# A change to a kernel

A Trainium2 kernel in raw Bass for eight cores. Each change is traced through the code before it is run; then its result is given, and at the end why.

## The inputs

From the reference program:

~~~python
D_MODEL = 1024
BATCH = 2
SEQ = 8192
DEPTH = 2
D_MIX = D_MODEL
HEAD_DIM = 64
N_HEADS = 8
N_KV_HEADS = 2
Q_PER_KV = N_HEADS // N_KV_HEADS
D_ATTN = N_HEADS * HEAD_DIM
D_KV = N_KV_HEADS * HEAD_DIM
WINDOW = 128
BLOCK = 128
N_GM_GROUPS = 8
GM_GROUP_DIM = 64
D_GM = N_GM_GROUPS * GM_GROUP_DIM
CHUNK = 128
D_IN = D_ATTN + 2 * D_KV + D_ATTN + 3 * D_GM
EPS = 1e-6
NEG_INF = -1e30
def setup_inputs(seed: int = 0) -> dict:
    key = jax.random.key(seed)
    ks = jax.random.split(key, 12)
    f32 = jnp.float32
    x = jax.random.normal(ks[0], (BATCH, SEQ, D_MODEL), f32)
    c = jax.random.normal(ks[1], (BATCH, D_MODEL), f32)
    w_ada = jax.random.normal(ks[2], (DEPTH, D_MODEL, 3 * D_MODEL), f32) * D_MODEL ** -0.5
    b_ada = jax.random.normal(ks[3], (DEPTH, 3 * D_MODEL), f32) * 0.02
    norm_gain = 1.0 + 0.01 * jax.random.normal(ks[4], (DEPTH, D_MODEL), f32)
    w_in = jax.random.normal(ks[5], (DEPTH, D_MODEL, D_IN), f32) * D_MODEL ** -0.5
    q_gain = 1.0 + 0.01 * jax.random.normal(ks[6], (DEPTH, HEAD_DIM), f32)
    k_gain = 1.0 + 0.01 * jax.random.normal(ks[7], (DEPTH, HEAD_DIM), f32)
    sink = jax.random.normal(ks[8], (DEPTH, N_HEADS), f32) * 0.5
    w_s = jax.random.normal(ks[9], (DEPTH, N_GM_GROUPS, CHUNK, CHUNK), f32) * (0.5 * CHUNK ** -0.5)
    b_s = 1.0 + 0.01 * jax.random.normal(ks[10], (DEPTH, N_GM_GROUPS, CHUNK), f32)
    w_out = jax.random.normal(ks[11], (DEPTH, D_MIX, D_MODEL), f32) * D_MIX ** -0.5
    return {"x": x, "c": c, "w_ada": w_ada, "b_ada": b_ada, "norm_gain": norm_gain,
            "w_in": w_in, "q_gain": q_gain, "k_gain": k_gain, "sink": sink,
            "w_s": w_s, "b_s": b_s, "w_out": w_out}
~~~

## The kernel

This version passes the check below. Parts that the changes do not touch are left out, as marked.

~~~python
import contextlib
import numpy as np
import ml_dtypes
import concourse.bass as bass
import concourse.mybir as mybir
from concourse.bass_utils import run_bass_kernel_spmd
F32 = mybir.dt.float32
BF16 = mybir.dt.bfloat16
AF = mybir.ActivationFunctionType
ALU = mybir.AluOpType
AX = mybir.AxisListType
D = 1024
SEQ = 8192
NCORES = 8
DEPTH = 2
# ... lines 16 to 22 left out
SECS = {"ga": (0, 512), "gg": (512, 512), "u": (1024, 512), "kv": (1536, 256), "vg": (1792, 512), "q": (2304, 512)}
class Queue:
# ... lines 25 to 27 left out
    def wait_ge(self, sem, value):
        if self.passed.get(sem, 0) < value:
            self.h.wait_ge(sem, value)
            self.passed[sem] = value
class Unit:
    def __init__(self, u, blocks, before):
        self.u, self.blocks, self.before = u, blocks, before
# ... lines 35 to 37 left out
        self.mixed = blocks[0][0] != blocks[-1][0]
        self.layer = blocks[0][0]
        self.pair = None
# ... lines 41 to 46 left out
def plan():
    lists = [[(0, 0)]] + [[(0, b), (0, b + 1)] for b in range(1, 18, 2)] + [[(0, 19), (1, 1)]]
    lists += [[(1, b), (1, b + 1)] for b in range(2, 17, 2)] + [[(1, 18)]]
    units, pairs = [], []
# ... lines 51 to 64 left out
def build_program():
# ... lines 66 to 69 left out
    IN = "ExternalInput"
# ... lines 71 to 78 left out
    wsT_d = dram("wsT", [DEPTH, 128, 8, 128], F32, IN)
# ... lines 80 to 84 left out
    def sb(name, shape, dt):
        return es.enter_context(nc.sbuf_tensor("sb_" + name, list(shape), dt))
    def sem(name):
        return es.enter_context(nc.semaphore(name))
# ... lines 89 to 98 left out
    WsT = sb("WsT", [128, DEPTH, 8, 128], BF16)
    Rb = sb("Rb", [128, DEPTH, 4, 128], BF16)
    gate_bc = sb("gate_bc", [128, DEPTH, D], F32)
    cond_bf = sb("cond_bf", [128, 8], BF16)
    zer = sb("zer", [128, 16], BF16)
    adacol = sb("adacol", [128, DEPTH, 16], F32)
    Gc = sb("Gc", [128, DEPTH, 8], F32)
    kg8 = sb("kg8", [128, DEPTH], F32)
    es_sl = sb("es_sl", [128, DEPTH, 4], F32)
# ... lines 108 to 128 left out
    bada_col = cols[:, 28:60].rearrange("p (l c) -> p l c", l=DEPTH)
    ng_col = cols[:, 60:76].rearrange("p (l c) -> p l c", l=DEPTH)
    qg_col, kg_col = cols[:, 76:78], cols[:, 78:80]
    sink_col = cols[:, 80:88].rearrange("p (l c) -> p l c", l=DEPTH)
    vsq = qsq[0]
    condbc = xh[:].bitcast(BF16)[:, 0:1024].rearrange("p (k n) -> p k n", k=8)
    ps = [es.enter_context(nc.psum_tensor(f"ps{i}", [128, 512], F32)) for i in range(8)]
    stg = gate_bc[:, 0, 0:512].rearrange("p (a b) -> p a b", a=4)
    stg2 = gate_bc[:, 1, 0:512].rearrange("p (a b) -> p a b", a=4)
    units, pairs = plan()
    place = {blk: (n, i) for n in units for i, blk in enumerate(n.blocks)}
# ... lines 140 to 144 left out
    for k in ("ga", "gg", "kv", "q"):
        n = SECS[k][1]
        woff[1, k] = WB[:, at:at + 8 * n].rearrange("p (k n) -> p k n", k=8)
        at += 8 * n
    ada0_st = [WB[:, 2048 * i:2048 * (i + 1)] for i in range(7)] + [hT[2].rearrange("p a b -> p (a b)")]
    gate0_st = WB[:, 0:8192].rearrange("p (k n) -> p k n", k=8)
    ada1_st = [WB[:, 2048 * i:2048 * (i + 1)].rearrange("p (k n) -> p k n", k=8) for i in range(7)]
    d_cols, d_mats, d_tab, d_bs = sem("d_cols"), sem("d_mats"), sem("d_tab"), sem("d_bs")
# ... lines 153 to 159 stand in the diff
    d_w = {k: sem("d_w" + k) for k in SECS}
    d_wo = [sem(f"d_wo{h}") for h in range(2)]
    s_eps, s_stg, s_rbh, s_rbl, s_rb = sem("s_eps"), sem("s_stg"), sem("s_rbh"), sem("s_rbl"), sem("s_rb")
    s_cond, s_condbc, s_es, s_kg8, s_zero, s_zer = (sem("s_" + n) for n in ("cond", "condbc", "es", "kg8", "zero", "zer"))
    s_ada0, s_g0, s_ada1, s_adad, s_gc = (sem("s_" + n) for n in ("ada0", "g0", "ada1", "adad", "gc"))
    s_xsq, s_ml, s_ms, s_xr, s_tr, s_ht = (sem("s_" + n) for n in ("xsq", "ml", "ms", "xr", "tr", "ht"))
    s_pk, s_ksq, s_kss, s_tkl, s_tk, s_kp = (sem("s_" + n) for n in ("pk", "ksq", "kss", "tkl", "tk", "kp"))
    s_vv, s_va, s_vo = sem("s_vv"), sem("s_va"), sem("s_vo")
    s_ga, s_sg, s_gg, s_sgg, s_u, s_ug = (sem("s_" + n) for n in ("ga", "sg", "gg", "sgg", "u", "ug"))
    s_vg, s_vsq, s_vred, s_svl, s_sv, s_vn, s_gm, s_ygm = (
        sem("s_" + n) for n in ("vg", "vsq", "vred", "svl", "sv", "vn", "gm", "ygm"))
    s_q, s_qsq, s_qss, s_tql, s_tq, s_qn = (sem("s_" + n) for n in ("q", "qsq", "qss", "tql", "tq", "qn"))
    s_sc, s_pt, s_pv, s_dd, s_rl, s_rd, s_t, s_ya = (
        sem("s_" + n) for n in ("sc", "pt", "pv", "dd", "rl", "rd", "t", "ya"))
    s_out, s_om, s_oa = sem("s_out"), sem("s_om"), sem("s_oa")
    groups = []
    for n in units:
        if n.mixed:
# ... lines 178 to 180 left out
    def norm_at(g):
        return {6: [9, 10], 7: [11, 12]}.get(g, [g + 3] if g < 6 else [g + 5] if g < 16 else [])
    def turn_at(g):
        us = {7: [10, 11]}.get(g, [g + 3] if g < 7 else [g + 4] if g < 16 else [])
# ... lines 185 to 191 stand in the diff
    def kslot(n, i):
        return (n.u % 4) * 2 + i
    def keys(p, i, r):
        return place[p.l, p.b[i] + r - 1]
    def done_with(n):
        return sum(p.unit.u <= n.u - 3 for p in pairs)
    def nth_x(n):
        return sum(m.xslot == n.xslot for m in units[:n.u + 1])
    def x_buf(n, i):
        if n.xslot is None:
            nth = {(0, 0): 1, (10, 0): 2, (10, 1): 3}[n.u, i]
            return xh, d_xh, 16 * nth
        return xres[n.xslot][i], d_x[n.xslot][i], 16 * nth_x(n)
    def stored(n, i):
        return d_st[n.xslot][i], 16 * sum(m.xslot == n.xslot and m.pair is not None for m in units[:n.u + 1])
# ... lines 207 to 213 stand in the diff
        def bank(i):
            if drained[i]:
                pe.wait_ge(*drained[i])
            return ps[i]
        def ada0():
# ... lines 219 to 229 left out
            drained[0] = (s_adad, 1)
        def gate0():
            pe.wait_ge(s_condbc, 1)
            for hf in range(2):
                bk = (0, 2)[hf]
                pg = bank(bk)
                for kc in range(8):
                    pe.wait_ge(d_gate0[kc // 4], 16)
                    m = nc.tensor.matmul(pg[:], lhsT=condbc[:, kc, :], rhs=gate0_st[:, kc, hf * 512:(hf + 1) * 512],
                                         start=(kc == 0), stop=(kc == 7))
                m.then_inc(s_g0, 1)
                drained[bk] = (s_adad, 2 + hf)
        def ada1(g, k, bk):
# ... lines 243 to 258 left out
            drained[bk] = (s_adad, 4 + pc)
        def turn(n, hf, bk):
            tb = bank(bk).bitcast(BF16)
            for c in range(4):
                for i in range(n.n):
                    pe.wait_ge(s_xr, n.before + i + 1)
                    m = nc.tensor.transpose(tb[:, c * 256 + i * 128:c * 256 + (i + 1) * 128],
                                            xr[i][:, (4 * hf + c) * 128:(4 * hf + c + 1) * 128], identb)
            m.then_inc(s_tr, 1)
            drained[bk] = (s_ht, 2 * n.u + hf + 1)
        def k_proj(n, bk):
            H = hT[n.u % 3]
            pk = bank(bk)
            parts = [(i, i + 1) for i in range(2)] if n.mixed else [(0, n.n)]
            for i0, i1 in parts:
                W = woff[n.blocks[i0][0], "kv"]
                pe.wait_ge(d_w["kv"], 16 * (n.blocks[i0][0] + 1))
# ... lines 276 to 281 left out
        def k_norm(n, bk):
            pe.wait_ge(s_ksq, n.u + 1)
            nc.tensor.matmul(ps[bk][:, 256:256 + n.w], lhsT=BD, rhs=ksq[:, 0:n.w], start=True, stop=True
                             ).then_inc(s_kss, 1)
        def v_proj(n, bk):
            H = hT[n.u % 3]
            pv = bank(bk)
            for i in range(n.n):
                W = woff[n.blocks[i][0], "kv"]
                for kc in range(8):
                    m = nc.tensor.matmul(pv[:, i * 128:(i + 1) * 128], lhsT=H[:, kc, i * 128:(i + 1) * 128],
                                         rhs=W[:, kc, 128:256], start=(kc == 0), stop=(kc == 7))
            m.then_inc(s_vv, 1)
            drained[bk] = (s_va, n.u + 1)
        def project(p, sec, jp, bk, signal, freed):
            H = hT[p.unit.u % 3]
            W = woff[p.l, sec]
            pe.wait_ge(d_w[sec], 16 * (p.l + 1))
# ... lines 300 to 308 left out
        def vgm(p, i, bk):
            H = hT[p.unit.u % 3]
            W = woff[p.l, "vg"]
            pe.wait_ge(d_w["vg"], 16 * (p.l + 1))
            o = bank(bk)
            for kc in range(8):
                m = nc.tensor.matmul(o[:], lhsT=H[:, kc, i * 128:(i + 1) * 128], rhs=W[:, kc, :],
                                     start=(kc == 0), stop=(kc == 7))
            m.then_inc(s_vg, 1)
# ... lines 318 to 324 stand in the diff
            for gr in range(8):
                m = nc.tensor.matmul(o[:, (gr // 2) * 128:(gr // 2 + 1) * 128], lhsT=vnpad[i][:, gr, :],
                                     rhs=WsT[:, p.l, gr, :], start=False, stop=(gr == 7), skip_group_check=True)
            m.then_inc(s_gm, 1)
            drained[bk] = (s_ygm, 2 * p.g + i + 1)
        def q_norm(p, jp, bk):
            qss = bank(bk)
            pe.wait_ge(s_qsq, 2 * p.g + jp + 1)
            nc.tensor.matmul(qss[:], lhsT=BD, rhs=qsq[jp][:], start=True, stop=True).then_inc(s_qss, 1)
            drained[bk] = (s_tql, 2 * p.g + jp + 1)
        def score(p, i, kv, r):
            if p is None:
                return
            t = (i * 2 + kv) * 3 + r
# ... lines 339 to 341 left out
            nc.tensor.matmul(sc[:], lhsT=identb, rhs=Ec[:, kv * 3 + r, :], start=True, stop=False)
            n, j = keys(p, i, r)
            pe.wait_ge(s_kp, n.u + 1)
            pe.wait_ge(s_qn, 2 * p.g + 2)
            nc.tensor.matmul(sc[:], lhsT=Kz[kv][:, kslot(n, j) * 128:(kslot(n, j) + 1) * 128],
                             rhs=QnT[p.g % 2][:, :, i * 128:(i + 1) * 128], start=False, stop=True).then_inc(s_sc, 1)
            drained[bk] = (s_pt, 12 * p.g + t + 1)
        def weigh(p, i, kv):
            if p is None:
                return
            bk = 5 + kv
            o = bank(bk)
            for r in range(3):
# ... lines 355 to 357 left out
                pe.wait_ge(s_pt, 12 * p.g + (i * 2 + kv) * 3 + r + 1)
                m = nc.tensor.matmul(o[:], lhsT=Vaug[:, kslot(n, j), kv, :], rhs=PT[kv * 3 + r][:], start=(r == 0),
# ... lines 360 to 362 left out
        def out(p, i, hf, bk):
# ... lines 364 to 366 left out
            for c in range(8):
# ... lines 368 to 374 left out
                m = nc.tensor.matmul(o[:], lhsT=y, rhs=Wout[:, c, hf * 512:(hf + 1) * 512],
                                     start=(c == 0), stop=(c == 7))
            m.then_inc(s_out, 1)
            drained[bk] = (s_oa, 4 * p.g + 2 * i + hf + 1)
# ... lines 379 to 451 stand in the diff
        turn(units[0], 1, 2)
        turn(units[1], 0, 7)
        turn(units[1], 1, 3)
        ada0()
# ... lines 456 to 460 left out
    def scalar_program():
        ac = Queue(nc.scalar)
        def square(gi):
            k = gi % 2
            if gi >= 2:
                ac.wait_ge(s_ml, gi - 1)
            for j, (n, i) in enumerate(groups[gi]):
                x, s, v = x_buf(n, i)
                ac.wait_ge(s, v)
                ac.wait_ge(s_tr, 2 * n.u)
                nc.scalar.activation(out=xr[i][:], in_=x[:], func=AF.Square, accum_out=ssb[k][:, j:j + 1]
                                     ).then_inc(s_xsq, 1)
        def scale(gi):
            k = gi % 2
            w = len(groups[gi])
            n, i = groups[gi][-1]
            ac.wait_ge(s_xsq, n.before + i + 1)
            ac.wait_ge(s_eps, 1)
            if gi >= 2:
                pn, pi = groups[gi - 2][-1]
                ac.wait_ge(s_xr, pn.before + pi + 1)
            nc.scalar.activation(out=msb[k][:, 0:w], in_=ssb[k][:, 0:w], func=AF.Ln, bias=eps_col[:, 0:1],
                                 scale=1.0 / D).then_inc(s_ml, 1)
            ac.wait_ge(s_ml, gi + 1)
            nc.scalar.activation(out=msb[k][:, 0:w], in_=msb[k][:, 0:w], func=AF.Exp, scale=-0.5).then_inc(s_ms, 1)
        def gate_attn(p, jp, bk):
            ac.wait_ge(s_ga, 2 * p.g + jp + 1)
            if p.g >= 2:
                ac.wait_ge(s_t, 2 * (p.g - 2) + 2)
            nc.scalar.activation(out=sg[p.g % 2][:, 2 * jp:2 * jp + 2, :],
                                 in_=ps[bk].rearrange("p (a b) -> p a b", a=2), func=AF.Silu).then_inc(s_sg, 1)
        def gate_gmlp(p, jp, bk):
            ac.wait_ge(s_gg, 2 * p.g + jp + 1)
            ac.wait_ge(s_ug, 2 * p.g)
            nc.scalar.activation(out=sgg[:, 2 * jp:2 * jp + 2, :], in_=ps[bk].rearrange("p (a b) -> p a b", a=2),
                                 func=AF.Silu).then_inc(s_sgg, 1)
        def k_square(n, bk):
            ac.wait_ge(s_pk, n.u + 1)
            ac.wait_ge(s_kss, n.u)
            nc.scalar.activation(out=ksq[:, 0:n.w], in_=ps[bk][:, 0:n.w], func=AF.Square).then_inc(s_ksq, 1)
        def k_scale(n, bk):
            ac.wait_ge(s_kss, n.u + 1)
            ac.wait_ge(s_kp, n.u)
            nc.scalar.activation(out=tk[:, 0:n.w], in_=ps[bk][:, 256:256 + n.w], func=AF.Ln, bias=eps_col[:, 0:1],
                                 scale=1.0 / 64).then_inc(s_tkl, 1)
            ac.wait_ge(s_tkl, n.u + 1)
            nc.scalar.activation(out=tk[:, 0:n.w], in_=tk[:, 0:n.w], func=AF.Exp, scale=-0.5).then_inc(s_tk, 1)
        def v_square(p, i, bk):
# ... lines 509 to 515 stand in the diff
            ac.wait_ge(s_vred, n)
            nc.scalar.activation(out=ssv[i][:], in_=ssv[i][:], func=AF.Ln, bias=eps_col[:, 0:1],
                                 scale=1.0 / 64).then_inc(s_svl, 1)
            ac.wait_ge(s_svl, n)
            nc.scalar.activation(out=ssv[i][:], in_=ssv[i][:], func=AF.Exp, scale=-0.5).then_inc(s_sv, 1)
# ... lines 521 to 527 stand in the diff
            ac.wait_ge(s_qss, n)
            ac.wait_ge(s_qn, n - 2)
            nc.scalar.activation(out=tq[jp][:], in_=ps[bk][:], func=AF.Ln, bias=eps_col[:, 0:1],
                                 scale=1.0 / 64).then_inc(s_tql, 1)
            ac.wait_ge(s_tql, n)
            nc.scalar.activation(out=tq[jp][:], in_=tq[jp][:], func=AF.Exp, scale=-0.5).then_inc(s_tq, 1)
        def prob(p, i, kv, r):
            if p is None:
                return
            t = (i * 2 + kv) * 3 + r
            ac.wait_ge(s_sc, 12 * p.g + t + 1)
            ac.wait_ge(s_pv, 4 * p.g + 2 * i + kv - 1)
            nc.scalar.activation(out=PT[kv * 3 + r][:], in_=ps[3 + t % 2][:], func=AF.Exp).then_inc(s_pt, 1)
        def invert(p, i):
            if p is None:
                return
            n = 2 * p.g + i + 1
            ac.wait_ge(s_dd, 2 * n)
            nc.scalar.activation(out=rden[:], in_=rden[:], func=AF.Ln).then_inc(s_rl, 1)
            ac.wait_ge(s_rl, n)
            nc.scalar.activation(out=rden[:], in_=rden[:], func=AF.Exp, scale=-1.0).then_inc(s_rd, 1)
        def step(g):
# ... lines 550 to 597 stand in the diff
                square(10)
                scale(10)
        ac.wait_ge(d_cols, 16)
        nc.scalar.activation(out=cond_bf[:], in_=ccol, func=AF.Silu).then_inc(s_cond, 1)
        nc.scalar.activation(out=es_sl[:], in_=sink_col, func=AF.Exp).then_inc(s_es, 1)
        for gi in (0, 1):
            square(gi)
            scale(gi)
        for g in range(-1, NPAIR):
            step(g)
        invert(pairs[-1], 1)
    def vector_program():
        ve = Queue(nc.vector)
        def normed(gi):
            for j, (n, i) in enumerate(groups[gi]):
                ve.wait_ge(s_ms, gi + 1)
                ve.wait_ge(s_tr, 2 * n.u)
                nc.vector.tensor_scalar(out=xr[i][:], in0=x_buf(n, i)[0][:], scalar1=msb[gi % 2][:, j:j + 1],
                                        scalar2=None, op0=ALU.mult).then_inc(s_xr, 1)
        def modulate(n, hf, bk):
            tb = ps[bk].bitcast(BF16)
            ve.wait_ge(s_gc, n.blocks[-1][0] + 1)
            if n.u >= 3:
# ... lines 621 to 627 stand in the diff
                for i0, i1 in parts:
                    l = n.blocks[i0][0]
                    kc = 4 * hf + c
                    x = nc.vector.tensor_scalar(
                        out=hT[n.u % 3][:, kc, i0 * 128:i1 * 128], in0=tb[:, c * 256 + i0 * 128:c * 256 + i1 * 128],
                        scalar1=Gc[:, l, kc:kc + 1], scalar2=adacol[:, l, kc:kc + 1], op0=ALU.mult, op1=ALU.add)
            x.then_inc(s_ht, 1)
        def k_place(n, bk):
# ... lines 636 to 640 left out
            parts = [(i, i + 1) for i in range(2)] if n.mixed else [(0, n.n)]
            for i0, i1 in parts:
                l = n.blocks[i0][0]
                for kv in range(2):
                    half = slice(kv * 64, (kv + 1) * 64)
                    x = nc.vector.scalar_tensor_tensor(
                        out=Kz[kv][half, kslot(n, i0) * 128:(kslot(n, i0) + i1 - i0) * 128],
                        in0=ps[bk][half, i0 * 128:i1 * 128], scalar=kg8[half, l:l + 1],
                        in1=tk[half, i0 * 128:i1 * 128], op0=ALU.mult, op1=ALU.mult)
            x.then_inc(s_kp, 1)
        def v_place(n, bk):
            ve.wait_ge(s_vv, n.u + 1)
            ve.wait_ge(s_pv, 4 * done_with(n))
            for i, (l, b) in enumerate(n.blocks):
                v0 = Vaug[:, kslot(n, i), 0, 0:64]
                to = bass.AP(tensor=v0.tensor, offset=v0.offset, ap=[list(v0.ap[0]), [192, 2], [1, 64]])
                x = nc.vector.tensor_scalar(out=to, in0=ps[bk][:, i * 128:(i + 1) * 128].rearrange(
                    "p (a e) -> p a e", a=2), scalar1=vmask[:, b:b + 1], scalar2=None, op0=ALU.mult)
            x.then_inc(s_va, 1)
        def gated_u(p, jp, bk):
            ve.wait_ge(s_u, 2 * p.g + jp + 1)
            ve.wait_ge(s_sgg, 2 * p.g + jp + 1)
            ve.wait_ge(s_ygm, 2 * p.g)
            nc.vector.tensor_tensor(out=ug[:, 2 * jp:2 * jp + 2, :], in0=ps[bk].rearrange("p (a b) -> p a b", a=2),
                                    in1=sgg[:, 2 * jp:2 * jp + 2, :], op=ALU.mult).then_inc(s_ug, 1)
        def v_reduce(p, i):
            n = 2 * p.g + i + 1
            ve.wait_ge(s_vsq, n)
            ve.wait_ge(s_vn, n - 2)
            nc.vector.tensor_reduce(out=ssv[i][:], in_=vsq[:].rearrange("p (g e) -> p g e", e=64), axis=AX.X,
                                    op=ALU.add).then_inc(s_vred, 1)
        def v_norm(p, i, bk):
            n = 2 * p.g + i + 1
            vb = vnpad[i][:, 0, 0:64]
            to = bass.AP(tensor=vb.tensor, offset=vb.offset, ap=[list(vb.ap[0]), [256, 4], [192, 2], [1, 64]])
            rv = ssv[i][:, 0:1]
            by = bass.AP(tensor=rv.tensor, offset=rv.offset, ap=[list(rv.ap[0]), [2, 4], [1, 2], [0, 64]])
            ve.wait_ge(s_sv, n)
            ve.wait_ge(s_gm, n - 2)
            nc.vector.tensor_tensor(out=to, in0=ps[bk].rearrange("p (pr two e) -> p pr two e", two=2, e=64), in1=by,
                                    op=ALU.mult).then_inc(s_vn, 1)
        def mixed(p, i, bk):
            ve.wait_ge(s_gm, 2 * p.g + i + 1)
            ve.wait_ge(s_ug, 2 * p.g + 2)
            ve.wait_ge(s_out, 4 * (p.g - 2) + 2 * i + 2)
            nc.vector.tensor_tensor(out=yTm[p.g % 2][:, :, i * 128:(i + 1) * 128],
                                    in0=ps[bk].rearrange("p (a b) -> p a b", a=4),
                                    in1=ug[:, :, i * 128:(i + 1) * 128], op=ALU.mult).then_inc(s_ygm, 1)
        def q_place(p, jp, bk):
            n = 2 * p.g + jp + 1
            ve.wait_ge(s_q, n)
            ve.wait_ge(s_tq, n)
            ve.wait_ge(s_sc, 12 * (p.g - 1))
            nc.vector.scalar_tensor_tensor(
                out=QnT[p.g % 2][:, 2 * jp:2 * jp + 2, :].rearrange("p a b -> p (a b)"), in0=ps[bk][:],
                scalar=qg_col[:, p.l:p.l + 1], in1=tq[jp][:], op0=ALU.mult, op1=ALU.mult).then_inc(s_qn, 1)
        def denominator(p, i, kv):
            if p is None:
                return
            d = slice(64 * (1 - kv), 64 * (1 - kv) + 64)
            o = slice(64 * kv, 64 * kv + 64)
            ve.wait_ge(s_pv, 4 * p.g + 2 * i + kv + 1)
            ve.wait_ge(s_ya, 2 * p.g + i)
            ve.wait_ge(s_es, 1)
            nc.vector.tensor_tensor(out=rden[o, :].rearrange("p (a b) -> p a b", a=4),
                                    in0=ps[5 + kv][d, :].rearrange("p (a b) -> p a b", a=4),
                                    in1=_bc_last(es_sl[d, p.l, :], 128), op=ALU.add).then_inc(s_dd, 1)
        def attend(p, i):
# ... lines 709 to 713 left out
            for kv in range(2):
                h = slice(64 * kv, 64 * kv + 64)
                x = nc.vector.tensor_tensor(out=yTa[i][h], in0=ps[5 + kv][h, :].rearrange("p (a b) -> p a b", a=4),
                                            in1=rden[h, :].rearrange("p (a b) -> p a b", a=4), op=ALU.mult)
            x.then_inc(s_ya, 1)
        def out(p, i, hf, bk):
            if p is None:
                return
            n = 4 * p.g + 2 * i + hf + 1
            cols = slice(hf * 512, (hf + 1) * 512)
            xs = xres[p.unit.xslot][i][:, cols]
            ve.wait_ge(s_out, n)
            ve.wait_ge(s_adad, 3 if p.l == 0 else 15)
            nc.vector.tensor_tensor(out=ps[bk][:], in0=ps[bk][:], in1=gate_bc[:, p.l, cols], op=ALU.mult
                                    ).then_inc(s_om, 1)
            ve.wait_ge(s_om, n)
            nc.vector.tensor_tensor(out=xs, in0=ps[bk][:], in1=xs, op=ALU.add).then_inc(s_oa, 1)
        def ada1(g, k, bk):
# ... lines 732 to 735 left out
            if pc < 8:
                nc.vector.tensor_tensor(out=adacol[:, 1, 2 * pc:2 * pc + 2], in0=ps[bk][:, 0:2],
                                        in1=bada_col[:, 1, 2 * pc:2 * pc + 2], op=ALU.add).then_inc(s_adad, 1)
                if pc == 7:
                    ve.wait_ge(s_adad, 11)
                    nc.vector.scalar_tensor_tensor(out=Gc[:, 1], in0=adacol[:, 1, 8:16], scalar=1.0, in1=ng_col[:, 1],
                                                   op0=ALU.add, op1=ALU.mult).then_inc(s_gc, 1)
            else:
                cols = slice((pc - 8) * 256, (pc - 7) * 256)
# ... lines 745 to 750 stand in the diff
                nc.vector.tensor_copy(out=Rb[:, l], in_=st).then_inc(s_rbh, 1)
                ve.wait_ge(s_rbh, l + 1)
                nc.vector.tensor_tensor(out=st[64:128], in0=st[64:128], in1=Rb[64:128, l], op=ALU.subtract
                                        ).then_inc(s_rbl, 1)
                ve.wait_ge(s_rbl, l + 1)
                nc.vector.tensor_copy(out=Rb[64:128, l], in_=st[64:128]).then_inc(s_rb, 1)
# ... lines 757 to 816 stand in the diff
        nc.vector.memset(eps_col[:], EPS).then_inc(s_eps, 1)
        nc.vector.memset(zer[:], 0.0).then_inc(s_zer, 1)
        nc.vector.memset(gate_bc[:, :, 0:512], 0.0).then_inc(s_stg, 1)
        ve.wait_ge(d_cols, 16)
        nc.vector.tensor_scalar(out=kg8[:], in0=kg_col, scalar1=0.125, scalar2=None, op0=ALU.mult).then_inc(s_kg8, 1)
        normed(0)
        ve.wait_ge(s_cond, 1)
        ve.wait_ge(s_xr, units[0].upto)
        nc.vector.tensor_copy(out=condbc, in_=_bc_last(cond_bf[:], 128)).then_inc(s_condbc, 1)
        normed(1)
        ve.wait_ge(s_ada0, 1)
        nc.vector.tensor_tensor(out=adacol[:, 0], in0=ps[0][:, 0:16], in1=bada_col[:, 0], op=ALU.add
                                ).then_inc(s_adad, 1)
        ve.wait_ge(s_adad, 1)
        nc.vector.scalar_tensor_tensor(out=Gc[:, 0], in0=adacol[:, 0, 8:16], scalar=1.0, in1=ng_col[:, 0],
                                       op0=ALU.add, op1=ALU.mult).then_inc(s_gc, 1)
        modulate(units[0], 0, 1)
        modulate(units[0], 1, 2)
        modulate(units[1], 0, 7)
        modulate(units[1], 1, 3)
        for g in range(-1, NPAIR):
            step(g)
        attend(pairs[-1], 1)
        out(pairs[-1], 1, 0, 0)
        out(pairs[-1], 1, 1, 1)
    def gpsimd_program():
        po = Queue(nc.gpsimd)
        def load_sec(l, k):
            nc.gpsimd.dma_start(out=woff[l, k], in_=w_in[k][l]).then_inc(d_w[k], 16)
# ... lines 846 to 861 left out
        def weight(p, i):
# ... lines 863 to 865 left out
            po.wait_ge(s_sg, 2 * p.g + 2)
            r = rden[:].rearrange("p (a b) -> p a b", a=4)
            nc.gpsimd.tensor_tensor(out=r, in0=r, in1=sg[p.g % 2][:, :, i * 128:(i + 1) * 128], op=ALU.mult
                                    ).then_inc(s_t, 1)
        def step(g):
            prev, a, b = at_step(g)
# ... lines 872 to 899 stand in the diff
            nc.gpsimd.dma_start(out=ada0_st[kc], in_=ada0_d[:, kc]).then_inc(d_ada0[kc], 16)
        for kv in range(2):
# ... lines 902 to 917 stand in the diff
        weight(pairs[-1], 1)
    def sync_program():
        sy = Queue(nc.sync)
        def load_x(n, i):
# ... lines 922 to 924 left out
            if l == 1:
                frm = x1_d
                sy.wait_ge(*stored(*place[0, b]))
            nc.sync.dma_start(out=x[:], in_=frm[b * 128:(b + 1) * 128, :]).then_inc(s, 16)
        def store(p, i):
# ... lines 930 to 933 left out
            sy.wait_ge(s_oa, 4 * p.g + 2 * i + 2)
            nc.sync.dma_start(out=to, in_=xres[p.unit.xslot][i][:]).then_inc(d_st[p.unit.xslot][i], 16)
        def refill(p):
# ... lines 937 to 939 left out
            for i in range(n.n):
                sy.wait_ge(*stored(p.unit, i))
# ... lines 942 to 944 left out
        sy.wait_ge(s_stg, 1)
        nc.sync.dma_start(out=gate_bc[0:128:32, :, 0:512], in_=bs_d).then_inc(d_bs, 16)
        load_x(units[0], 0)
        for i in range(2):
            load_x(units[1], i)
# ... lines 950 to 962 stand in the diff
        for g in range(-1, NPAIR):
            prev, a, b = at_step(g)
            store(prev, 1)
            refill(prev)
            if g == 5:
                sy.wait_ge(s_ada1, 12)
                load_x(units[10], 0)
            store(a, 0)
            if g == 6:
                sy.wait_ge(s_xr, units[10].before + 1)
                load_x(units[10], 1)
        store(pairs[-1], 1)
        for s in range(4):
            for i in range(2):
                last = max((m for m in units if m.xslot == s and m.pair), key=lambda m: m.u)
                sy.wait_ge(*stored(last, i))
# ... lines 979 to 984 left out
def _host_constants():
# ... lines 986 to 989 left out
    for kv in range(2):
        for r in range(3):
            dist = (128 + ql - kl, np.abs(ql - kl), 128 + kl - ql)[r]
            for j in range(4):
                E[:, kv * 3 + r, j, :] = np.where(dist <= 128, -slopes[kv * 4 + j] * dist, MASKV)
# ... lines 995 to 1065 left out
~~~

## The check

Each version is built for the chip and then run in the instruction-level simulator with its race detector on. The run must end, and the outputs must be finite and agree with the reference within bounds. A version can fail by a data race, a semaphore race, a deadlock, NaN or inf, wrong values, a read of memory that it has not written, or a refusal by the build. The simulator fills memory that was never written with NaN and refuses most reads of bytes that still belong to an earlier tile.

## Change 1, to the kernel above

~~~diff
--- before.py
+++ after.py
@@ -153,7 +153,8 @@
     d_gbias = [sem(f"d_gbias{l}") for l in range(DEPTH)]
     d_x = [[sem(f"d_x{s}_{i}") for i in range(2)] for s in range(4)]
     d_st = [[sem(f"d_st{s}_{i}") for i in range(2)] for s in range(4)]
-    d_xh, d_wst = sem("d_xh"), sem("d_wsT")
+    d_xh = sem("d_xh")
+    d_wst = [sem(f"d_wsT{l}") for l in range(DEPTH)]
     d_ada0 = [sem(f"d_ada0_{k}") for k in range(8)]
     d_gate0 = [sem(f"d_gate0_{k}") for k in range(2)]
     d_ada1 = [sem(f"d_ada1_{k}") for k in range(7)]
@@ -185,7 +186,7 @@
         return [units[u] for u in us]
     def kv_at(g):
         us = {-1: [0, 1], 8: [10, 11]}.get(g, [g + 2] if g < 8 else [g + 3])
-        return [units[u] for u in us]
+        return [units[u] for u in us if u < len(units)]
     def at_step(g):
         p = [pairs[i] if 0 <= i < NPAIR else None for i in (g - 1, g, g + 1)]
         return p[0], p[1], p[2]
@@ -207,7 +208,7 @@
     def after(n):
         return next((m for m in units[n.u + 1:] if m.xslot == n.xslot), None)
     def ada1_piece(g, k):
-        return (g - 1) * 3 + k if 1 <= g <= 4 else None
+        return (g - 2) * 3 + k if 2 <= g <= 5 else None
     def tensor_program():
         pe = Queue(nc.tensor)
         drained = [None] * 8
@@ -318,7 +319,7 @@
             drained[bk] = (s_vn, 2 * p.g + i + 1)
         def gmlp(p, i, bk):
             o = bank(bk)
-            pe.wait_ge(d_wst, 16 * DEPTH)
+            pe.wait_ge(d_wst[p.l], 16)
             pe.wait_ge(s_rb, DEPTH)
             nc.tensor.matmul(o[:], lhsT=Lb, rhs=Rb[:, p.l], start=True, stop=False, skip_group_check=True)
             pe.wait_ge(s_vn, 2 * p.g + i + 1)
@@ -379,73 +380,80 @@
         def step(g):
             prev, a, b = at_step(g)
             turns, kvs = turn_at(g), kv_at(g)
-            if b:
-                project(b, "ga", 0, 0, s_ga, s_sg)
-                project(b, "ga", 1, 7, s_ga, s_sg)
-                project(b, "gg", 0, 2, s_gg, s_sgg)
-                project(b, "gg", 1, 1, s_gg, s_sgg)
-                ada1(g, 0, 0)
+            late = g == 1
+            if a:
+                project(a, "ga", 0, 0, s_ga, s_sg)
+                project(a, "ga", 1, 7, s_ga, s_sg)
+                project(a, "gg", 0, 2, s_gg, s_sgg)
+                project(a, "gg", 1, 1, s_gg, s_sgg)
+            ada1(g, 0, 0)
+            score(a, 0, 0, 0)
+            if not late:
                 out(prev, 1, 0, 0)
-                score(a, 0, 0, 0)
+            score(a, 0, 0, 1)
+            if not late:
                 out(prev, 1, 1, 7)
-                score(a, 0, 0, 1)
-                project(b, "u", 0, 2, s_u, s_ug)
-                ada1(g, 1, 0)
-                score(a, 0, 0, 2)
-                project(b, "u", 1, 1, s_u, s_ug)
-                ada1(g, 2, 7)
-                score(a, 0, 1, 0)
-            else:
-                score(a, 0, 0, 0)
-                score(a, 0, 0, 1)
-                score(a, 0, 0, 2)
-                score(a, 0, 1, 0)
-                out(prev, 1, 0, 0)
-                out(prev, 1, 1, 7)
+            score(a, 0, 0, 2)
+            if a:
+                vgm(a, 0, 2)
+            score(a, 0, 1, 0)
+            if a:
+                project(a, "u", 0, 1, s_u, s_ug)
+            weigh(a, 0, 0)
+            score(a, 0, 1, 1)
+            if a:
+                project(a, "u", 1, 7, s_u, s_ug)
             if len(turns) > 1:
                 turn(turns[0], 0, 7)
-                turn(turns[0], 1, 2)
+                turn(turns[0], 1, 0)
             for n in kvs[:-1]:
                 k_proj(n, 0)
                 v_proj(n, 7)
                 k_norm(n, 0)
-            k_proj(kvs[-1], 0)
-            weigh(a, 0, 0)
-            score(a, 0, 1, 1)
-            if b:
-                vgm(b, 0, 2)
-            k_norm(kvs[-1], 0)
+            if kvs:
+                k_proj(kvs[-1], 0)
             score(a, 0, 1, 2)
-            v_proj(kvs[-1], 7)
-            if b:
-                vgm(b, 1, 1)
+            if a:
+                vgm(a, 1, 1)
+            if kvs:
+                k_norm(kvs[-1], 0)
             weigh(a, 0, 1)
             score(a, 1, 0, 0)
+            if late:
+                gate0()
+                for i in range(2):
+                    out(prev, i, 0, 2)
+                    out(prev, i, 1, 7)
+            if kvs:
+                v_proj(kvs[-1], 2)
             if b:
-                project(b, "q", 0, 0, s_q, s_qn)
+                project(b, "q", 0, 7, s_q, s_qn)
             score(a, 1, 0, 1)
+            if a:
+                gmlp(a, 0, 0)
             if b:
                 project(b, "q", 1, 2, s_q, s_qn)
             score(a, 1, 0, 2)
             if b:
-                gmlp(b, 0, 1)
-                q_norm(b, 0, 7)
+                q_norm(b, 0, 1)
             weigh(a, 1, 0)
+            if turns:
+                turn(turns[-1], 0, 0)
             score(a, 1, 1, 0)
             if b:
-                q_norm(b, 1, 1)
-            if turns:
-                turn(turns[-1], 0, 7)
+                q_norm(b, 1, 7)
+            if a:
+                gmlp(a, 1, 1)
             score(a, 1, 1, 1)
-            if b:
-                gmlp(b, 1, 0)
-            if g == 0:
-                gate0()
-            out(a, 0, 0, 1)
+            if g != 0:
+                out(a, 0, 0, 2)
+            ada1(g, 1, 1)
             score(a, 1, 1, 2)
             if turns:
-                turn(turns[-1], 1, 2)
-            out(a, 0, 1, 7)
+                turn(turns[-1], 1, 0)
+            ada1(g, 2, 1)
+            if g != 0:
+                out(a, 0, 1, 7)
             weigh(a, 1, 1)
         pe.wait_ge(d_mats, 16)
         turn(units[0], 0, 1)
@@ -509,7 +517,7 @@
             n = 2 * p.g + i + 1
             ac.wait_ge(s_vg, n)
             ac.wait_ge(s_vred, n - 1)
-            ac.wait_ge(s_qss, 2 * p.g)
+            ac.wait_ge(s_qss, 2 * p.g + 2)
             nc.scalar.activation(out=vsq[:], in_=ps[bk][:], func=AF.Square).then_inc(s_vsq, 1)
         def v_scale(p, i):
             n = 2 * p.g + i + 1
@@ -521,7 +529,7 @@
         def q_square(p, jp, bk):
             ac.wait_ge(s_q, 2 * p.g + jp + 1)
             ac.wait_ge(s_qss, 2 * p.g + jp - 1)
-            ac.wait_ge(s_vred, 2 * p.g + 2)
+            ac.wait_ge(s_vred, 2 * p.g)
             nc.scalar.activation(out=qsq[jp][:], in_=ps[bk][:], func=AF.Square).then_inc(s_qsq, 1)
         def q_scale(p, jp, bk):
             n = 2 * p.g + jp + 1
@@ -550,48 +558,52 @@
             prev, a, b = at_step(g)
             kvs, norms = kv_at(g), norm_at(g)
             invert(prev, 1)
-            if b:
-                gate_attn(b, 0, 0)
-                gate_attn(b, 1, 7)
-                gate_gmlp(b, 0, 2)
-                gate_gmlp(b, 1, 1)
+            if a:
+                gate_attn(a, 0, 0)
+                gate_attn(a, 1, 7)
+                gate_gmlp(a, 0, 2)
+                gate_gmlp(a, 1, 1)
             if g == 7:
                 square(11)
                 scale(11)
             prob(a, 0, 0, 0)
             prob(a, 0, 0, 1)
             prob(a, 0, 0, 2)
-            prob(a, 0, 1, 0)
-            for n in kvs[:-1]:
-                k_square(n, 0)
-                k_scale(n, 0)
-            k_square(kvs[-1], 0)
-            prob(a, 0, 1, 1)
-            if b:
-                v_square(b, 0, 2)
-            k_scale(kvs[-1], 0)
-            prob(a, 0, 1, 2)
-            if b:
-                v_scale(b, 0)
             if norms:
                 gi = 12 if g == 7 else norms[0]
                 square(gi)
                 scale(gi)
+            if a:
+                v_square(a, 0, 2)
+            prob(a, 0, 1, 0)
+            prob(a, 0, 1, 1)
+            if a:
+                v_scale(a, 0)
+            for n in kvs[:-1]:
+                k_square(n, 0)
+                k_scale(n, 0)
+            if kvs:
+                k_square(kvs[-1], 0)
+            prob(a, 0, 1, 2)
+            if a:
+                v_square(a, 1, 1)
+            if kvs:
+                k_scale(kvs[-1], 0)
+            if a:
+                v_scale(a, 1)
+            prob(a, 1, 0, 0)
+            invert(a, 0)
             if b:
-                v_square(b, 1, 1)
-            invert(a, 0)
-            prob(a, 1, 0, 0)
-            if b:
-                v_scale(b, 1)
-                q_square(b, 0, 0)
+                q_square(b, 0, 7)
             prob(a, 1, 0, 1)
             if b:
                 q_square(b, 1, 2)
             prob(a, 1, 0, 2)
             if b:
-                q_scale(b, 0, 7)
-                q_scale(b, 1, 1)
+                q_scale(b, 0, 1)
             prob(a, 1, 1, 0)
+            if b:
+                q_scale(b, 1, 7)
             prob(a, 1, 1, 1)
             prob(a, 1, 1, 2)
             if g == 6:
@@ -621,7 +633,8 @@
                 m = units[n.u - 3]
                 ve.wait_ge(s_vv, m.u + 1)
                 if m.pair:
-                    ve.wait_ge(s_q, 2 * m.pair.g + 2)
+                    ve.wait_ge(s_vg, 2 * m.pair.g + 2)
+                    ve.wait_ge(s_u, 2 * m.pair.g + 2)
             ve.wait_ge(s_tr, 2 * n.u + hf + 1)
             parts = [(i, i + 1) for i in range(2)] if n.mixed else [(0, n.n)]
             for c in range(4):
@@ -745,6 +758,13 @@
                 ve.wait_ge(d_gbias[1], 16)
                 nc.vector.tensor_tensor(out=gate_bc[:, 1, cols], in0=ps[bk][:, 0:256], in1=gate_bc[:, 1, cols],
                                         op=ALU.add).then_inc(s_adad, 1)
+        def gate0():
+            ve.wait_ge(d_gbias[0], 16)
+            for hf in range(2):
+                ve.wait_ge(s_g0, hf + 1)
+                cs = slice(hf * 512, (hf + 1) * 512)
+                nc.vector.tensor_tensor(out=gate_bc[:, 0, cs], in0=ps[(0, 2)[hf]][:], in1=gate_bc[:, 0, cs],
+                                        op=ALU.add).then_inc(s_adad, 1)
         def tables():
             ve.wait_ge(d_bs, 16)
             for l, st in enumerate((stg, stg2)):
@@ -757,60 +777,65 @@
         def step(g):
             prev, a, b = at_step(g)
             turns, kvs, norms = turn_at(g), kv_at(g), norm_at(g)
+            late = g == 1
             attend(prev, 1)
             if g == -1:
                 tables()
             ada1(g, 0, 0)
-            out(prev, 1, 0, 0)
-            out(prev, 1, 1, 7)
+            if not late:
+                out(prev, 1, 0, 0)
+                out(prev, 1, 1, 7)
             if g == 7:
                 normed(11)
-            if b:
-                gated_u(b, 0, 2)
-            ada1(g, 1, 0)
-            if b:
-                gated_u(b, 1, 1)
-            ada1(g, 2, 7)
+            if a:
+                v_reduce(a, 0)
+                gated_u(a, 0, 1)
+            denominator(a, 0, 0)
+            if a:
+                v_norm(a, 0, 2)
+                gated_u(a, 1, 7)
             if g == 7:
                 modulate(turns[0], 0, 7)
-                modulate(turns[0], 1, 2)
+                modulate(turns[0], 1, 0)
             for n in kvs[:-1]:
                 v_place(n, 7)
                 k_place(n, 0)
-            denominator(a, 0, 0)
-            if b:
-                v_reduce(b, 0)
-                v_norm(b, 0, 2)
-            k_place(kvs[-1], 0)
-            v_place(kvs[-1], 7)
-            denominator(a, 0, 1)
             if norms:
                 normed(12 if g == 7 else norms[0])
+            if a:
+                v_reduce(a, 1)
+            denominator(a, 0, 1)
+            if kvs:
+                k_place(kvs[-1], 0)
+            if a:
+                v_norm(a, 1, 1)
+            if late:
+                gate0()
+                for i in range(2):
+                    out(prev, i, 0, 2)
+                    out(prev, i, 1, 7)
+            if kvs:
+                v_place(kvs[-1], 2)
+            attend(a, 0)
+            if a:
+                mixed(a, 0, 0)
             if b:
-                v_reduce(b, 1)
-                v_norm(b, 1, 1)
-            attend(a, 0)
-            if b:
-                mixed(b, 0, 1)
-                q_place(b, 0, 0)
+                q_place(b, 0, 7)
             denominator(a, 1, 0)
+            if turns:
+                modulate(turns[-1], 0, 0)
             if b:
                 q_place(b, 1, 2)
+            if a:
+                mixed(a, 1, 1)
+            if g != 0:
+                out(a, 0, 0, 2)
+            ada1(g, 1, 1)
             if turns:
-                modulate(turns[-1], 0, 7)
-            if b:
-                mixed(b, 1, 0)
-            if g == 0:
-                for hf in range(2):
-                    ve.wait_ge(s_g0, hf + 1)
-                    ve.wait_ge(d_gbias[0], 16)
-                    cs = slice(hf * 512, (hf + 1) * 512)
-                    nc.vector.tensor_tensor(out=gate_bc[:, 0, cs], in0=ps[(0, 2)[hf]][:], in1=gate_bc[:, 0, cs],
-                                            op=ALU.add).then_inc(s_adad, 1)
-            out(a, 0, 0, 1)
-            if turns:
-                modulate(turns[-1], 1, 2)
-            out(a, 0, 1, 7)
+                modulate(turns[-1], 1, 0)
+            ada1(g, 2, 1)
+            if g != 0:
+                out(a, 0, 1, 7)
             denominator(a, 1, 1)
             if g == 6:
                 normed(10)
@@ -872,28 +897,28 @@
             weight(prev, 1)
             for n in kv_at(g):
                 ones(n)
-            if g == 7:
+            if g == 8:
                 po.wait_ge(s_u, 18)
                 load_sec(1, "u")
             if g == 9:
                 po.wait_ge(s_out, 36)
                 load_wout(1)
             weight(a, 0)
-            if g == 0:
+            if g == 1:
                 po.wait_ge(s_g0, 2)
                 for pc in range(7):
                     load_ada1(pc)
-            if g == 2:
+            if g == 3:
                 for pc in range(7, 10):
                     load_ada1(pc)
-            if g == 3:
+            if g == 4:
                 for pc in range(10, 12):
                     load_ada1(pc)
-            if g == 4:
+            if g == 5:
                 po.wait_ge(s_ada1, 12)
                 for k in ("ga", "gg", "kv", "q"):
                     load_sec(1, k)
-            if g == 7:
+            if g == 8:
                 po.wait_ge(s_vg, 18)
                 load_sec(1, "vg")
         for kc in range(8):
@@ -902,16 +927,15 @@
             nc.gpsimd.memset(Kz[kv][:], 0.0)
         nc.gpsimd.memset(vnpad[0][:], 0.0)
         nc.gpsimd.memset(vnpad[1][:], 0.0).then_inc(s_zero, 1)
-        for k in ("ga", "gg", "u", "kv", "vg"):
+        for k in ("q", "kv", "ga", "gg", "vg", "u"):
             load_sec(0, k)
-        for l in range(DEPTH):
-            nc.gpsimd.dma_start(out=WsT[:, l], in_=wsT_d[l]).then_inc(d_wst, 16)
-        load_sec(0, "q")
+        nc.gpsimd.dma_start(out=WsT[:, 0], in_=wsT_d[0]).then_inc(d_wst[0], 16)
         po.wait_ge(s_ada0, 1)
         for h in range(2):
             nc.gpsimd.dma_start(out=gate0_st[:, 4 * h:4 * h + 4], in_=gate0_d[:, 4 * h:4 * h + 4]
                                 ).then_inc(d_gate0[h], 16)
         load_wout(0)
+        nc.gpsimd.dma_start(out=WsT[:, 1], in_=wsT_d[1]).then_inc(d_wst[1], 16)
         po.wait_ge(d_cols, 16)
         for g in range(-1, NPAIR):
             step(g)
@@ -950,13 +974,13 @@
         sy.wait_ge(d_ada0[5], 16)
         for i in range(2):
             load_x(units[2], i)
-        sy.wait_ge(d_w["ga"], 16)
+        sy.wait_ge(d_w["q"], 16)
         nc.sync.dma_start(out=Ec[:], in_=e_d).then_inc(d_tab, 16)
         sy.wait_ge(s_rb, DEPTH)
         for l in range(DEPTH):
             nc.sync.dma_start(out=gate_bc[:, l, :], in_=bada_gate_d[l].partition_broadcast(128)
                               ).then_inc(d_gbias[l], 16)
-        sy.wait_ge(d_w["vg"], 16)
+        sy.wait_ge(d_w["ga"], 16)
         for n in units[3:5]:
             for i in range(2):
                 load_x(n, i)
~~~

### Trace

1. Hunks in diff order.
- `d_wst`: split into one semaphore per layer.
- `kv_at`: clipped to existing units.
- `ada1_piece`: moved from steps 1..4 to 2..5.
- `gmlp`: waits `d_wst[p.l]`.
- Tensor `step`: ga, gg, u, vg and gmlp move from pair b to pair a, q stays with b, and banks 0, 1, 2, 7 are reassigned. `gate0` moves to step 1.
- `v_square`/`q_square`: new counts on `s_qss` and `s_vred` (shared buffer `vsq = qsq[0]`).
- Scalar `step`: reordered; the `norms` block moves ahead of `v_square`.
- `modulate`: hT guard becomes `s_vg` and `s_u`.
- Vector: `gate0` split out, `step` reordered; `v_reduce(a, 0)` now precedes `gated_u`.
- GpSimd: loads one step later, sections reordered.
- Sync: two load triggers changed.

2. `WsT`. Each layer's DMA increments its own `d_wst[l]` by 16 and `gmlp` waits 16 on that one. The Trainium skill says only the full 16 means all data landed, and that in-flight DMAs sharing a semaphore can mislead. One semaphore per layer meets this. Closed.

3. Plan sizes. Units: 1 + 9 + 1 mixed + 8 + 1 = 20. Pairs are units 1..9 and 11..18, so g = 0..16. At step g<9, a is unit g+1 and b is unit g+2. `kv_at(16)` asks for unit 19 (g+3), which exists. Beyond that the new clip would apply, but the steps end at 16. Nothing fails here.

4. Does `vsq = qsq[0]` survive? At step g, `q_norm` of pair a ran in step g-1, giving `s_qss` = 2g+2, exactly what `v_square` waits for. `q_square(b,...)` waits `s_vred >= 2*b.g` = 2(a.g)+2, both reductions of a. For b = 0 that is 0; for step 0, `v_square` waits 2. Closed by these two waits.

5. hT reuse. `turn` in step g fills unit g+3 in slot (g+3)%3, last held by unit g, which is pair g-1. Its q ran at step g-2, and its ga, gg, u, vg at step g-1. `modulate` waits `s_vg` and `s_u` at 2(g-1)+2. PE matmuls complete in program order, so ga and gg, issued before u, are covered too. Closed.

6. Gate and ada counts. `s_adad`: 1 from ada0, 2 and 3 from `gate0` at step 1, then 4+pc: step 2 gives 4..6, step 5 gives 13..15. `pc == 7` waits 11 = 4+7. Closed. Loads of pieces 7..9 at step 3 follow the use of pieces 0..2 at step 2; 10 and 11 at step 4 follow 3 and 4 at step 3. The waits of `load_ada1` itself are left out.
At step 1 vector `gate0` stands after `k_place(kvs[-1], 0)`, and PE `gate0` takes banks 0 and 2 after `k_norm` and `vgm`. The GpSimd wait `s_g0, 2` follows `weight(a, 0)`, which needs only `weigh(a,0,*)` and `invert(a, 0)`, neither behind a GpSimd ada1 load. No cycle appears there.

7. Ordinary step, middle trip g = 3. Scalar runs `square(6)` before `v_square(a,0,2)`. `square` waits `s_tr >= 2*n.u` = 12. `turn` increments `s_tr` once per half, and units 0..5 were turned through step 2, so 12 is already reachable without step 3. `normed(6)` and `turn(6)` come later in the step. PE `q_norm(b,1,7)` needs bank 7 freed by `q_place(b,0,7)`; its inputs `q_norm(b,0,1)` and `q_scale(b,0,1)` are earlier. Closed.

8. Special step g = 7: does moving the norm block matter? `norm_at(7)` is [11, 12], `turn_at(7)` is [10, 11]. The scalar code does `square(11)` at the start, then `gi = 12 if g == 7`, `square(gi)`. The lines building the groups are left out, but the printed uses fix the numbering: `x_buf` names (10,0) and (10,1) as separate loads of the single `xh`, and sync loads (10,1) only after `s_xr` reaches `units[10].before + 1`. So groups 10 and 11 are the two halves of unit 10 and group 12 is unit 11.
`square(12)` therefore does `ac.wait_ge(s_tr, 2 * n.u)` = 22. Units 0..9 give 20; the last two come from unit 10, turned only in step 7 by `turn(turns[0], 0, 7)` and `turn(turns[0], 1, 0)`.

9. What do those turns wait for? On PE at step 7 the preceding user of bank 7 is `project(a, "u", 1, 7, s_u, s_ug)`. `turn` calls `bank(7)`, and the tail of `project` is left out; its `freed` argument names `s_ug`, which for a.g = 7, jp = 1 means 16. The only producer of the 16th `s_ug` is vector `gated_u(a, 1, 7)`.
Vector order at step 7: `normed(11)`, `v_reduce(a, 0)`, `gated_u(a, 0, 1)`, `denominator(a, 0, 0)`, `v_norm(a, 0, 2)`, `gated_u(a, 1, 7)`. The very first `v_reduce(a, 0)` has n = 15 and waits `s_vsq >= 15`. Previous steps supplied 14.
The 15th comes from scalar `v_square(a, 0, 2)`, which now stands after `square(gi); scale(gi)`.

10. The loop: scalar `square(12)` waits `s_tr` 22; PE `turn(unit 10, 0, 7)` waits `s_ug` 16; vector is held at `v_reduce(a, 0)` waiting `s_vsq` 15; scalar has not reached `v_square`. Each wait sits in its own engine's in-order stream.
Could another route break it? Scores do not: t = 4 in bank 3 needs only `prob` t = 2, already issued, so PE really reaches the turn and stops there. In the old order `v_square(b,0,2)` preceded `square(12)`, and vector did `gated_u` and `modulate(turns[0], ...)` before `v_reduce`, so no loop existed. Followed to failure.

11. Remaining places. At step 8 `po.wait_ge(s_u, 18)` sits before `weight(a, 0)`, and PE u of pair 8 does not need that weight. `s_out` 36 at step 9 is met by `out(prev, 1, 1, 7)`. `s_ada1` 12 at step 5 frees both WB and `condbc` after the last piece. These close. No earlier unordered access was found in steps -1..6.

12. Ranking. The circular wait of step 10 is fixed by program order, so it holds on every schedule, provided `project` records its `freed` semaphore as its signature indicates. Nothing before step 7 was found to fail. The forecast is a three-engine hang at step 7, Scalar, Tensor and Vector each waiting for the next.

Verdict before the run: it deadlocks (chance of passing: 4 in 100).

### Result

The version deadlocked.

~~~text
DeadlockException: Deadlock detected!
simulate(): machine quiescent with 5 timeline(s) still parked — deadlock:
  Core 0: DVE waits for ACT, ACT waits for PE, PE waits for DVE.
  Core 0: DVE is stuck at I-8091 (EventSemaphore, just before kernel.py:683): s_vsq (Sem188) is 14 and must be >= 15. ACT I-6560 (Activation, kernel.py:521) would add 1, but comes 10 instructions after I-6550, where ACT is stuck; 19 more instructions would add to it.
  Core 0: ACT is stuck at I-6550 (EventSemaphore, just before kernel.py:479): s_tr (Sem170) is 20 and must be >= 22. PE I-2865 (Matmult, kernel.py:266) would add 1, but comes 10 instructions after I-2855, where PE is stuck; 19 more instructions would add to it.
  Core 0: PE is stuck at I-2855 (EventSemaphore, just before kernel.py:266): s_ug (Sem186) is 14 and must be >= 16. DVE I-8097 (TensorTensor, kernel.py:677) would add 1, but comes 6 instructions after I-8091, where DVE is stuck; 19 more instructions would add to it.
  Core 0: PL is stuck at I-9026 (EventSemaphore, just before kernel.py:893): s_rd (Sem206) is 14 and must be >= 15. ACT I-6591 (Activation, kernel.py:556) would add 1, but comes 41 instructions after I-6550, where ACT is stuck; 19 more instructions would add to it.
  Core 0: SP is stuck at I-9191 (EventSemaphore, just before kernel.py:959): s_oa (Sem211) is 28 and must be >= 30. DVE I-8170 (TensorTensor, kernel.py:743) would add 1, but comes 79 instructions after I-8091, where DVE is stuck; 39 more instructions would add to it.
~~~

## Trying a fix

Step 10 found this loop: DVE at `s_vsq` 14 of 15, ACT at `s_tr` 20 of 22, PE at `s_ug` 14 of 16. `square(12)` must follow both `v_square(a, 0, 2)` and `v_scale(a, 0)`, because `v_norm(a, 0, 2)` also precedes `gated_u(a, 1, 7)`.

~~~diff
--- before.py
+++ after.py
@@ -570,14 +570,14 @@
             prob(a, 0, 0, 1)
             prob(a, 0, 0, 2)
+            if a:
+                v_square(a, 0, 2)
+            prob(a, 0, 1, 0)
+            prob(a, 0, 1, 1)
+            if a:
+                v_scale(a, 0)
             if norms:
                 gi = 12 if g == 7 else norms[0]
                 square(gi)
                 scale(gi)
-            if a:
-                v_square(a, 0, 2)
-            prob(a, 0, 1, 0)
-            prob(a, 0, 1, 1)
-            if a:
-                v_scale(a, 0)
             for n in kvs[:-1]:
                 k_square(n, 0)
~~~

ACT now supplies `s_vsq` 15 and `s_sv` 15 before waiting for `s_tr` 22, so DVE reaches `gated_u(a, 1, 7)` and PE the two turns. `normed(12)` needs `s_ms` 13, which no later ACT work delays. At step 8 `square(13)` needs only `s_tr` 24 from step 7. No wait count changes. The remaining risk is a fault from step 7 onward that the hang hid, perhaps around the mixed unit or in left-out lines. Chance of passing: 84 in 100.

The patched version passed the check.

The run confirms that moving the block breaks the loop on the simulator; the patched version was not run on a chip. It cures the fault and keeps the rest of the change. It gives up the early `square` and `scale` in every step, though only step 7 needs them later; by the printed waits a move tied to `g == 7` would do. The forecast's "needs only `s_tr` 24" is short: `square(13)` also waits for `s_ml` and the x load.

## Why change 1 failed

The deciding rule, from the code and message, is that a queue cannot pass its own unmet wait. Before the change two orders protected these lines: Scalar issued `v_square(b, 0, 2)` and `v_scale(b, 0)` ahead of `square(gi)`, and Vector issued `gated_u` ahead of `v_reduce`. A chip would hang as well: the Trainium skill names unsatisfiable semaphore waits as a usual cause of hangs (not run).

The trace in hindsight. The forecast of the trace was right, and steps 8 to 10 decided it. Step 9 rested on the left-out tail of `project` and step 8 on the left-out grouping; the printed `s_ug` and `s_tr` counts bear both out. Step 10 names `v_square(a, 0, 2)` alone. `v_scale(a, 0)` stood behind `square(12)` too, and `v_norm(a, 0, 2)` needs it.

Step 3, "At step g<9, a is unit g+1 and b is unit g+2": at g = 8, b is `pairs[9]`, unit 11. Step 6, "needs only `weigh(a,0,*)` and `invert(a, 0)`": `weight` also has `po.wait_ge(s_sg, 2 * p.g + 2)`, met by `gate_attn` earlier in that step.

Step 5, "`turn` in step g fills unit g+3 in slot (g+3)%3": this holds only up to step 6. Step 7 turns units 10 and 11 and later steps turn unit g+4, so at steps 7 and 8 units 11 and 12 take the slots of units 8 and 9, pairs 7 and 8, whose u and vg run in that same step; `modulate` counts by `m.pair.g`, so its guard still covers them. None of these touches the finding. Step 6 on `load_ada1` and step 11 on `condbc` lean on left-out lines.

To carry over. When per-step work is reordered across several in-order queues, trace each special step, here the one that turns two units, and follow every moved wait through the semaphores it depends on, those of PSUM bank reuse included, to see whether it comes back to its own queue.
